# Dense FFN product with joined hi/lo activations, merged split-activation tiles, and zero-padded attention value weights

A Trainium2 kernel in Tile, reviewed for correctness before it was run.

## The reference

~~~python
import math
import jax, jax.numpy as jnp
from jax import lax
import numpy as np
D_MODEL = 1024
BATCH = 1
SEQ = 256
DEPTH = 2
HEAD_DIM = 64
NSA_HEADS = 8
NSA_KV_HEADS = 2
NSA_GROUP = NSA_HEADS // NSA_KV_HEADS
RET_HEADS = 8
CMP_BLOCK = 32
CMP_STRIDE = 16
CMP_HIDDEN = 256
SEL_BLOCK = 64
N_SELECT = 16
N_LOCAL_SEL = 2
WINDOW = 512
Q_BLOCK = 128
RET_CHUNK = 128
D_FF = 3584
N_EXPERTS = 8
TOP_K = 2
PLE_DIM = 256
EPS = 1e-6
NEG_INF = -1e30
BIG = 1e9
N_DENSE = (DEPTH + 1) // 2
N_MOE = DEPTH // 2
NSA_Q_COLS = NSA_HEADS * HEAD_DIM
NSA_KV_COLS = NSA_KV_HEADS * HEAD_DIM
NSA_GATE_COLS = 3 * NSA_HEADS
RET_COLS = RET_HEADS * HEAD_DIM
SPLIT_SIZES = (NSA_Q_COLS,) + (NSA_KV_COLS,) * 6 + (NSA_GATE_COLS,) + (RET_COLS,) * 4
IN_COLS = NSA_Q_COLS + 6 * NSA_KV_COLS + NSA_GATE_COLS + 4 * RET_COLS
MIX_WIDTH = NSA_Q_COLS + RET_COLS
kernel_name = "hybrid_nsa_retention_moe_ple"
def rmsnorm(x, g):
    xf = x.astype(jnp.float32)
    y = xf * lax.rsqrt(jnp.mean(xf * xf, axis=-1, keepdims=True) + EPS)
    return (y * g.astype(jnp.float32)).astype(x.dtype)
def alibi_slopes(n):
    return jnp.exp2(-8.0 * jnp.arange(1, n + 1, dtype=jnp.float32) / n)
def masked_softmax(logits, valid):
    l = jnp.where(valid, logits, NEG_INF)
    m = jnp.max(l, axis=-1, keepdims=True)
    e = jnp.where(valid, jnp.exp(l - m), 0.0)
    return e / jnp.maximum(jnp.sum(e, axis=-1, keepdims=True), 1e-30)
def compress(k, pos, w1, w2):
    b, g, s, d = k.shape
    r = CMP_BLOCK // CMP_STRIDE
    nch = s // CMP_STRIDE
    nc = nch - r + 1
    chunks = k.reshape(b, g, nch, CMP_STRIDE, d)
    w1r = w1.reshape(r, CMP_STRIDE, d, CMP_HIDDEN)
    u = jnp.einsum('bgncd,rcdh->bgnrh', chunks, w1r)
    hid = jnp.einsum('ld,ldh->h', pos, w1)
    for a in range(r):
        hid = hid + u[:, :, a:a + nc, a, :]
    return jnp.einsum('bgnh,hd->bgnd', jax.nn.gelu(hid), w2)
def nsa_mixer(q, kc, vc, ks, vs, kw, vw, gate_logits, cmp_pos, cmp_w1, cmp_w2):
    f32 = jnp.float32
    b, s, _, d = q.shape
    G, R = NSA_KV_HEADS, NSA_GROUP
    q = q.astype(f32) * (d ** -0.5)
    to_bgsd = lambda t: jnp.transpose(t.astype(f32), (0, 2, 1, 3))
    kc, vc, ks, vs, kw, vw = [to_bgsd(t) for t in (kc, vc, ks, vs, kw, vw)]
    k_cmp = compress(kc, cmp_pos[0].astype(f32), cmp_w1[0].astype(f32), cmp_w2[0].astype(f32))
    v_cmp = compress(vc, cmp_pos[1].astype(f32), cmp_w1[1].astype(f32), cmp_w2[1].astype(f32))
    nc = k_cmp.shape[2]
    nsel = s // SEL_BLOCK
    n_pick = min(N_SELECT, nsel)
    cmp_start = jnp.arange(nc) * CMP_STRIDE
    cmp_end = cmp_start + CMP_BLOCK - 1
    sel_start = jnp.arange(nsel) * SEL_BLOCK
    overlap = (jnp.minimum(cmp_start[:, None] + CMP_BLOCK, sel_start[None, :] + SEL_BLOCK)
               > jnp.maximum(cmp_start[:, None], sel_start[None, :])).astype(f32)
    ks_blk = ks.reshape(b, G, nsel, SEL_BLOCK, d)
    vs_blk = vs.reshape(b, G, nsel, SEL_BLOCK, d)
    kw_pad = jnp.pad(kw, ((0, 0), (0, 0), (WINDOW, 0), (0, 0)))
    vw_pad = jnp.pad(vw, ((0, 0), (0, 0), (WINDOW, 0), (0, 0)))
    slopes = alibi_slopes(NSA_HEADS).reshape(G, R)
    gates = jax.nn.sigmoid(gate_logits.astype(f32)).reshape(b, s, 3, G, R)
    gather = jax.vmap(jax.vmap(lambda blocks, ix: blocks[ix]))
    blk = jnp.arange(nsel)
    def block(i):
        t0 = i * Q_BLOCK
        t = t0 + jnp.arange(Q_BLOCK)
        qb = lax.dynamic_slice_in_dim(q, t0, Q_BLOCK, axis=1).reshape(b, Q_BLOCK, G, R, d)
        dist_c = t[:, None] - cmp_end[None, :]
        s_c = jnp.einsum('bqgrd,bgnd->bgrqn', qb, k_cmp)
        p_c = masked_softmax(s_c - slopes[:, :, None, None] * dist_c.astype(f32), dist_c >= 0)
        o_c = jnp.einsum('bgrqn,bgnd->bgrqd', p_c, v_cmp)
        imp = jnp.einsum('bgrqn,nm->bgqm', p_c, overlap)
        back = (t // SEL_BLOCK)[:, None] - blk[None, :]
        forced = (blk[None, :] == 0) | ((back >= 0) & (back < N_LOCAL_SEL))
        score = jnp.where(forced, BIG, jnp.where(back >= 0, imp, -BIG))
        _, idx = lax.top_k(score, n_pick)
        k_pick = gather(ks_blk, idx)
        v_pick = gather(vs_blk, idx)
        pos = idx[..., None] * SEL_BLOCK + jnp.arange(SEL_BLOCK)
        dist_s = t[None, None, :, None, None] - pos
        s_s = jnp.einsum('bqgrd,bgqkld->bgrqkl', qb, k_pick)
        logit_s = (s_s - slopes[None, :, :, None, None, None] * dist_s[:, :, None].astype(f32))
        logit_s = logit_s.reshape(b, G, R, Q_BLOCK, n_pick * SEL_BLOCK)
        valid_s = (dist_s >= 0)[:, :, None].reshape(b, G, 1, Q_BLOCK, n_pick * SEL_BLOCK)
        p_s = masked_softmax(logit_s, valid_s).reshape(b, G, R, Q_BLOCK, n_pick, SEL_BLOCK)
        o_s = jnp.einsum('bgrqkl,bgqkld->bgrqd', p_s, v_pick)
        kwb = lax.dynamic_slice_in_dim(kw_pad, t0, WINDOW + Q_BLOCK, axis=2)
        vwb = lax.dynamic_slice_in_dim(vw_pad, t0, WINDOW + Q_BLOCK, axis=2)
        kpos = t0 - WINDOW + jnp.arange(WINDOW + Q_BLOCK)
        dist_w = t[:, None] - kpos[None, :]
        valid_w = (dist_w >= 0) & (dist_w < WINDOW) & (kpos[None, :] >= 0)
        s_w = jnp.einsum('bqgrd,bgkd->bgrqk', qb, kwb)
        p_w = masked_softmax(s_w - slopes[:, :, None, None] * dist_w.astype(f32), valid_w)
        o_w = jnp.einsum('bgrqk,bgkd->bgrqd', p_w, vwb)
        gb = lax.dynamic_slice_in_dim(gates, t0, Q_BLOCK, axis=1)
        gb = jnp.transpose(gb, (2, 0, 3, 4, 1))[..., None]
        o = gb[0] * o_c + gb[1] * o_s + gb[2] * o_w
        return jnp.transpose(o, (0, 3, 1, 2, 4)).reshape(b, Q_BLOCK, NSA_HEADS * d)
    out = lax.map(block, jnp.arange(s // Q_BLOCK))
    return jnp.transpose(out, (1, 0, 2, 3)).reshape(b, s, NSA_HEADS * d)
def retention(q, k, v, g, gn_gain):
    f32 = jnp.float32
    b, s, h, d = q.shape
    C = RET_CHUNK
    n = s // C
    log_gamma = jnp.log1p(-jnp.exp2(-5.0 - jnp.arange(h, dtype=f32)))
    pos = jnp.arange(C, dtype=f32)
    diff = pos[:, None] - pos[None, :]
    decay_in = jnp.where(diff >= 0, jnp.exp(jnp.maximum(diff, 0.0)[None] * log_gamma[:, None, None]), 0.0)
    xi = jnp.exp((pos + 1.0)[None] * log_gamma[:, None])[..., None]
    zeta = jnp.exp((C - 1.0 - pos)[None] * log_gamma[:, None])[..., None]
    g_chunk = jnp.exp(C * log_gamma)[:, None, None]
    def chunks(t):
        return jnp.transpose(t.astype(f32).reshape(b, n, C, h, d), (1, 0, 3, 2, 4))
    qc, kc, vc = chunks(q), chunks(k) * (d ** -0.5), chunks(v)
    def step(state, inp):
        qi, ki, vi = inp
        inner = jnp.einsum('bhnd,bhmd->bhnm', qi, ki) * decay_in
        o = (jnp.einsum('bhnm,bhme->bhne', inner, vi)
             + jnp.einsum('bhnd,bhde->bhne', qi, state) * xi)
        state = g_chunk * state + jnp.einsum('bhmd,bhme->bhde', ki * zeta, vi)
        return state, o
    state0 = jnp.zeros((b, h, d, d), f32)
    _, o = lax.scan(step, state0, (qc, kc, vc))
    o = jnp.transpose(o, (1, 0, 3, 2, 4)).reshape(b, s, h, d)
    mu = jnp.mean(o, axis=-1, keepdims=True)
    var = jnp.mean(jnp.square(o - mu), axis=-1, keepdims=True)
    o = ((o - mu) * lax.rsqrt(var + EPS)).reshape(b, s, h * d) * gn_gain.astype(f32)
    return (jax.nn.silu(g.astype(f32)).reshape(b, s, h * d) * o).astype(q.dtype)
def swiglu(x, wg, wu, wd):
    return (jax.nn.silu(x @ wg) * (x @ wu)) @ wd
def moe(x, router, wg, wu, wd):
    b, s, dm = x.shape
    xt = x.reshape(-1, dm)
    logits = (xt @ router).astype(jnp.float32)
    top_v, top_i = lax.top_k(logits, TOP_K)
    w = jax.nn.softmax(top_v, axis=-1)
    gate = jnp.sum(jax.nn.one_hot(top_i, N_EXPERTS, dtype=jnp.float32) * w[..., None], axis=1)
    out = jnp.zeros(xt.shape, jnp.float32)
    for e in range(N_EXPERTS):
        out = out + gate[:, e:e + 1] * swiglu(xt, wg[e], wu[e], wd[e]).astype(jnp.float32)
    return out.astype(x.dtype).reshape(b, s, dm)
def setup_inputs(seed: int = 0) -> dict:
    key = jax.random.key(seed)
    k = jax.random.split(key, 21)
    nrm = lambda kk, shape, scale: jax.random.normal(kk, shape, jnp.float32) * scale
    gain = lambda kk, shape: 1.0 + 0.01 * jax.random.normal(kk, shape, jnp.float32)
    return {
        "x": nrm(k[0], (BATCH, SEQ, D_MODEL), 1.0),
        "p": nrm(k[1], (DEPTH, BATCH, SEQ, PLE_DIM), 1.0),
        "w_in": nrm(k[2], (DEPTH, D_MODEL, IN_COLS), D_MODEL ** -0.5),
        "w_out": nrm(k[3], (DEPTH, MIX_WIDTH, D_MODEL), MIX_WIDTH ** -0.5),
        "g_mix": gain(k[4], (DEPTH, D_MODEL)),
        "g_ffn": gain(k[5], (DEPTH, D_MODEL)),
        "g_ple": gain(k[6], (DEPTH, D_MODEL)),
        "g_final": gain(k[7], (D_MODEL,)),
        "cmp_pos": nrm(k[8], (DEPTH, 2, CMP_BLOCK, HEAD_DIM), 0.1),
        "cmp_w1": nrm(k[9], (DEPTH, 2, CMP_BLOCK, HEAD_DIM, CMP_HIDDEN), (CMP_BLOCK * HEAD_DIM) ** -0.5),
        "cmp_w2": nrm(k[10], (DEPTH, 2, CMP_HIDDEN, HEAD_DIM), CMP_HIDDEN ** -0.5),
        "ret_gn": gain(k[11], (DEPTH, RET_COLS)),
        "ffn_gate": nrm(k[12], (N_DENSE, D_MODEL, D_FF), D_MODEL ** -0.5),
        "ffn_up": nrm(k[13], (N_DENSE, D_MODEL, D_FF), D_MODEL ** -0.5),
        "ffn_down": nrm(k[14], (N_DENSE, D_FF, D_MODEL), D_FF ** -0.5),
        "moe_router": nrm(k[15], (N_MOE, D_MODEL, N_EXPERTS), D_MODEL ** -0.5),
        "moe_gate": nrm(k[16], (N_MOE, N_EXPERTS, D_MODEL, D_FF), D_MODEL ** -0.5),
        "moe_up": nrm(k[17], (N_MOE, N_EXPERTS, D_MODEL, D_FF), D_MODEL ** -0.5),
        "moe_down": nrm(k[18], (N_MOE, N_EXPERTS, D_FF, D_MODEL), D_FF ** -0.5),
        "ple_proj": nrm(k[19], (DEPTH, PLE_DIM, D_MODEL), PLE_DIM ** -0.5),
        "ple_gate": nrm(k[20], (DEPTH, D_MODEL, D_MODEL), D_MODEL ** -0.5),
    }
def reference(x, p, w_in, w_out, g_mix, g_ffn, g_ple, g_final, cmp_pos, cmp_w1, cmp_w2, ret_gn,
              ffn_gate, ffn_up, ffn_down, moe_router, moe_gate, moe_up, moe_down, ple_proj, ple_gate):
    b, s, _ = x.shape
    split_points = np.cumsum(SPLIT_SIZES)[:-1].tolist()
    h = x
    for i in range(DEPTH):
        hn = rmsnorm(h, g_mix[i])
        z = hn @ w_in[i]
        (q_n, kc, vc, ks, vs, kw, vw, gl, q_r, k_r, v_r, g_r) = jnp.split(z, split_points, axis=-1)
        kvr = lambda t: t.reshape(b, s, NSA_KV_HEADS, HEAD_DIM)
        rr = lambda t: t.reshape(b, s, RET_HEADS, HEAD_DIM)
        a = nsa_mixer(q_n.reshape(b, s, NSA_HEADS, HEAD_DIM), kvr(kc), kvr(vc), kvr(ks), kvr(vs),
                      kvr(kw), kvr(vw), gl, cmp_pos[i], cmp_w1[i], cmp_w2[i]).astype(h.dtype)
        r = retention(rr(q_r), rr(k_r), rr(v_r), rr(g_r), ret_gn[i])
        h = h + jnp.concatenate([a, r], axis=-1) @ w_out[i]
        hn = rmsnorm(h, g_ffn[i])
        if i % 2 == 0:
            f = swiglu(hn, ffn_gate[i // 2], ffn_up[i // 2], ffn_down[i // 2])
        else:
            f = moe(hn, moe_router[i // 2], moe_gate[i // 2], moe_up[i // 2], moe_down[i // 2])
        h = h + f
        h = h + (p[i] @ ple_proj[i]) * jax.nn.sigmoid(rmsnorm(h, g_ple[i]) @ ple_gate[i])
    return rmsnorm(h, g_final)
_drawn_inputs = setup_inputs
def setup_inputs(seed=0):
    import zlib
    import numpy as np
    out = dict(_drawn_inputs(seed))
    spreads = {}
    factors = {'g_ple': 200.0, 'g_final': 188.901, 'ret_gn': 10.033, 'g_ffn': 5.103, 'cmp_pos': 3.239}
    for name, (base, spread) in spreads.items():
        noise = np.random.default_rng([zlib.crc32(name.encode()), seed]).standard_normal(out[name].shape)
        drawn = base * np.exp(spread * noise) if base else spread * noise
        out[name] = __import__('jax').numpy.asarray(drawn.astype(out[name].dtype))
    for name, factor in factors.items():
        out[name] = (out[name] * factor).astype(out[name].dtype)
    return out
~~~

## The kernel before

This version passed the check below.

Parts that the change does not touch are left out, as marked.

~~~python
from contextlib import ExitStack, nullcontext
import numpy as np
import concourse.bass as bass
import concourse.tile as tile
from concourse import mybir
from concourse._compat import with_exitstack
F32 = mybir.dt.float32
F32R = mybir.dt.float32r
I32 = mybir.dt.int32
AF = mybir.ActivationFunctionType
ALU = mybir.AluOpType
AX = mybir.AxisListType
S, D, FF, NE, PLE = 256, 1024, 3584, 8, 256
DEPTH = 2
KC = D // 128
NT = S // 128
FCH = FF // 512
GRP, UNIT, MORE = 4, 32, 2
NB = 3
FIX = 64
BIG = 1e30
EPS = 1e-6
RAWS, PARTS = 8, 3
def slope(g, r):
    return 2.0 ** -(g * 4 + r + 1)
def shape_constants():
# ... lines 27 to 66 left out
    c["whose"] = np.tile(np.kron(np.eye(GRP), np.ones((UNIT, 1))), (1, 2)).astype(np.float32)
# ... lines 68 to 83 left out
def trunk(ctx: ExitStack, tc: tile.TileContext, a, cst, at, out, stop=None):
# ... lines 85 to 87 left out
    base = ctx.enter_context(tc.tile_pool(name="base", bufs=1))
    rawp = ctx.enter_context(tc.tile_pool(name="rawp", bufs=RAWS))
    hip = ctx.enter_context(tc.tile_pool(name="hip", bufs=PARTS))
    lop = ctx.enter_context(tc.tile_pool(name="lop", bufs=PARTS))
    nrm = ctx.enter_context(tc.tile_pool(name="nrm", bufs=1))
    small = ctx.enter_context(tc.tile_pool(name="small", bufs=2))
    psw = ctx.enter_context(tc.tile_pool(name="psw", bufs=4, space=bass.MemoryType.PSUM))
    psa = ctx.enter_context(tc.tile_pool(name="psa", bufs=4, space=bass.MemoryType.PSUM))
    def bank(n=512):
        w = psw.tile([128, 512], F32, name="w")
        return w
    def acc():
        w = psa.tile([128, 512], F32, name="acc")
        return w
    h = base.tile([128, NT, D], F32, name="h")
    pack = base.tile([128, cst["pack"].shape[1]], F32, name="pack")
    K = {n: pack[:, o0:o1] for n, (o0, o1) in at.items()}
    K["free"] = pack[:, at["qscale"][0]:at["qscale"][0] + 512]
    ident = K["ident"]
    gT = base.tile([128, 128], F32, name="gT")
    tri = base.tile([128, 2, 128], F32R, name="tri")
    one = small.tile([128, 128], F32, name="diag")
# ... lines 110 to 112 left out
    rt = base.tile([128, KC, NE], F32, name="rt")
# ... lines 114 to 120 left out
    def rest_in(N):
# ... lines 122 to 126 left out
        rows = nrm.tile([128, 128], F32, name="junk")
# ... lines 128 to 136 left out
    HALF = slice(0, 512), slice(512, 1024)
    marks = {}
    def load(src, shape, behind=None, parts=1):
        n = shape[0] * shape[1]
        raw = rawp.tile([128, 2048], F32, name="raw")
# ... lines 142 to 146 left out
    def order(i, before):
        if before is not None:
            tc.add_manual_dep(i.ins, before.ins.name,
# ... lines 150 to 154 left out
    def split(raws, shape, behind=()):
        n = shape[0] * shape[1]
        hi = hip.tile([128, 2048], F32R, name="hi")
        lo = lop.tile([128, 2048], F32R, name="lo")
# ... lines 159 to 165 left out
        return tuple(x[:, :n].rearrange("p (a b) -> p a b", b=shape[1]) for x in (hi, lo))
    def weights(src, shape, cuts=2, behind=(), load_behind=None, parts=1):
        raw, _ = load(src, shape, load_behind, parts)
        m = shape[0] * shape[1] // cuts
        return split([raw[:, j * m:(j + 1) * m] for j in range(cuts)], shape, behind)
    def part(w, kk, cols=slice(None)):
        return pair(w, slice(None), kk, cols)
    def mm3(o, l, r, start, stop, skip=False, behind=None):
        order(nc.tensor.matmul(o, l[0], r[0], start=start, stop=False, skip_group_check=skip), behind)
        nc.tensor.matmul(o, l[0], r[1], start=False, stop=False, skip_group_check=skip)
        nc.tensor.matmul(o, l[1], r[0], start=False, stop=stop, skip_group_check=skip)
    def pair(x, *ix):
        return x[0].__getitem__(ix), x[1].__getitem__(ix)
    def rsqrt(v, n):
        x = small.tile([128, n], F32, name="rs_x", bufs=1)
        y = small.tile([128, n], F32, name="rs_y", bufs=1)
        w = small.tile([128, n], F32, name="rs_w", bufs=1)
        it = small.tile([128, n], I32, name="rs_i", bufs=1)
# ... lines 184 to 191 left out
    class Norm:
        def __init__(self, src, late=(True, True), last=False):
            self.last = last
            self.src, self.late, self.due, self.sums = src, late, [[], []], [[], []]
            self.g = nrm.tile([128, D], F32, name="gb")
            self.x = None
            self.ss = small.tile([128, NT, 3], F32, name="ss")
# ... lines 199 to 203 left out
        def part(self, t, c):
            if self.x is None:
                self.x = nrm.tile([128, NT, D], F32, name="xn")
            self.due[t].append(c)
            if self.last:
                return
# ... lines 210 to 214 left out
        def squares(self, t, behind=None):
            for c in self.due[t]:
                n = len(self.sums[t])
                self.sums[t].append(self.ss[:, t, n:n + 1])
                junk = nrm.tile([128, 512], F32, name="junk")[:, 0:c.stop - c.start]
                order(nc.scalar.activation(junk, h[:, t, c], AF.Square, scale=1.0 / 32.0, accum_out=self.sums[t][n]), behind)
            self.due[t] = []
        def begin(self):
            self.hi = nrm.tile([128, KC, S], F32R, name="xhi")
            self.lo = nrm.tile([128, KC, S], F32R, name="xlo")
            return self.hi, self.lo
        def tile(self, t):
            q = slice(t * 128, (t + 1) * 128)
            for b in range(KC // 4):
                p = bank()
                for j in range(4):
                    k = 4 * b + j
                    nc.tensor.transpose(p[:, j * 128:(j + 1) * 128], self.x[:, t, k * 128:(k + 1) * 128], ident)
                pv = p.rearrange("p (k s) -> p k s", k=4)
                ks = slice(4 * b, 4 * b + 4)
                hi = nc.scalar.copy(self.hi[:, ks, q], pv)
                lo = nc.vector.tensor_tensor(self.lo[:, ks, q], pv, self.hi[:, ks, q].bitcast(F32), op=ALU.subtract)
            return ((hi, lo),) * 2
        def factors(self, t, times=(), behind=None):
            self.squares(t, behind)
            x, y, w, v = (small.tile([128, 1], F32, name="r1_" + c) for c in "xywv")
            it = small.tile([128, 1], I32, name="r1_i")
# ... lines 242 to 252 left out
            r = small.tile([128, 1 + len(times)], F32, name=f"r{t}")
# ... lines 254 to 256 left out
    def along(rs):
        p = bank()
        for t in range(NT):
            d = small.tile([128, 128], F32, name="diag")
            nc.vector.tensor_scalar(d, ident, rs[t], None, op0=ALU.mult)
            nc.tensor.matmul(p[:, t * 128:(t + 1) * 128], ones, d, start=True, stop=True)
        R = nrm.tile([128, S], F32, name="R")
        nc.vector.tensor_copy(R, p[:, 0:S])
        return R
    def to_pair(pool, src, shape, name, bufs=None):
        hi = pool.tile(shape, F32R, name=name + "h", bufs=bufs)
        lo = pool.tile(shape, F32R, name=name + "l", bufs=bufs)
        nc.scalar.copy(hi, src)
        nc.vector.tensor_tensor(lo, src, hi.bitcast(F32), op=ALU.subtract)
        return hi, lo
    def accumulate(src, nk, lhs, finish, early=(), ready=(), last=None, behind={}):
        po = [[(c, acc()) for c in HALF] for t in range(NT)]
        c, p = po[-1].pop()
# ... lines 275 to 277 left out
        early = list(early)
        def one(t, c, p, u, kk, w):
            k = 2 * u + kk
            mm3(p, lhs(k, t), part(w, kk, c), start=(k == 0), stop=(k == nk - 1))
# ... lines 282 to 299 left out
        for t in range(NT):
            for c, p in po[t]:
# ... lines 302 to 304 left out
                finish(t, c, p)
    def residual(N, rs=None):
        def finish(t, c, p):
            hs = h[:, t, c]
# ... lines 309 to 316 left out
    def mixer(i, pool, N, after, between, then, first, heads):
        x = N.begin()
        filled = N.tile(0)
# ... lines 320 to 326 left out
        def proj_t(w, jobs):
            for u in range(2):
                for kk in range(4):
                    for o, sl, first in jobs:
                        mm3(o, part(w[u], kk, sl), pair(x, slice(None), 4 * u + kk),
                            start=(u == 0 and kk == 0 and first), stop=(u == 1 and kk == 3), skip=True)
        def proj(w, jobs, us=(0, 1), behind=None):
            for u in us:
                for kk in range(4):
# ... lines 336 to 341 left out
        mn0 = [pool.tile([128, 4, 128], F32R, name=z) for z in ("mnh", "mnl")]
        vr = pool.tile([128, NT, 512], F32, name="vr")
        for t in range(NT):
            o = bank()
            proj(w, [(o, slice(0, 512), t, True)])
            if t == 0:
                between()
                N.tile(1)
# ... lines 350 to 352 left out
        R = along(rs)
# ... lines 354 to 358 left out
        xsb = pool.tile([128, 2, 16, 32], F32, name="xs")
# ... lines 360 to 373 left out
        for br, src in ((2, pk[0]), (1, pk[1])):
            kz[br] = pool.tile([128, 2, S], F32, name=f"kz{br}")
# ... lines 376 to 383 left out
        qT = pool.tile([128, 4, S], F32, name="qT")
# ... lines 385 to 388 left out
        brief = stack.enter_context(tc.tile_pool(name="nsap", bufs=1, reuse_waits="tile"))
        w2 = brief.tile([128, 2, 2, 64], F32, name="w2")
        nc.sync.dma_start(w2, a["cmp_w2"][i].rearrange("v (c p) d -> p v c d", p=128))
        us = []
        for kv in range(2):
            pu = acc()
            wv = a["cmp_w1"][i, kv].rearrange("(j a) d n -> (a d) j n", a=2)
            for u in range(2):
                raw, v = load(wv[:, 8 * u:8 * u + 8, :], (8, 256))
                for jj in range(8):
                    j = 8 * u + jj
                    ct = j % 4
                    nc.tensor.matmul(pu[32 * ct:32 * ct + 32, 0:256], xsb[:, kv, j, :], v[:, jj, :],
                                     start=(j < 4), stop=(j >= 12), tile_position=(0, 32 * ct),
                                     skip_group_check=True)
            b = brief.tile([128, 256], F32, name=f"us{kv}")
            nc.scalar.copy(b, pu[:, 0:256])
            us.append(b)
        w = cols(1536, 280)
        pv = [acc(), acc()]
        jobs = [(pv[t][:, 0:280], slice(0, 280), t, True) for t in range(NT)]
        proj(w, jobs, (0,))
        pt = bank()
        for kv in range(2):
            for c in range(2):
                o = (kv * 2 + c) * 32
                nc.tensor.matmul(pt[:, o:o + 32], us[kv][:, c * 128:(c + 1) * 128], K["comb"], start=True, stop=True)
        hid = brief.tile([128, 2, 2, 32], F32, name="hid")
        nc.scalar.activation(hid.rearrange("p v c n -> p (v c n)"), pt[:, 0:128], AF.Gelu_apprx_tanh)
        proj(w, jobs, (1,))
        vsw = brief.tile([128, NT, 2, 128], F32, name="vsw")
        gates = brief.tile([128, NT, 24], F32, name="gates")
        for t in range(NT):
            nc.vector.tensor_scalar(vsw[:, t].rearrange("p b c -> p (b c)"), pv[t][:, 0:256], rs[t], None, op0=ALU.mult)
            nc.scalar.activation(gates[:, t], pv[t][:, 256:280], AF.Exp, scale=f[t][1])
        nc.vector.tensor_scalar(gates, gates, 1.0, None, op0=ALU.add)
        nc.vector.reciprocal(gates, gates)
        gv = gates.rearrange("p t (b g r) -> p t b r g", b=3, g=2)
        pc = bank()
        for g in range(2):
            for c in range(2):
                nc.tensor.matmul(pc[g * 64:(g + 1) * 64, g * 16:g * 16 + 16], w2[:, 0, c, :],
                                 hid[:, 0, c, g * 16:g * 16 + 16], start=(c == 0), stop=(c == 1),
                                 tile_position=(0, 64 * g))
        kcz = pool.tile([128, 32], F32, name="var")
        nc.vector.memset(kcz, 0.0)
# ... lines 435 to 438 left out
        hr = brief.tile([128, 2, 4, 32], F32, name="hr")
        nc.vector.tensor_copy(hr, hid[:, 1, :, None, :].to_broadcast([128, 2, 4, 32]))
        for c in range(2):
            nc.tensor.matmul(pvr[:, 0:64], hr[:, c].rearrange("p r n -> p (r n)"), w2[:, 1, c, :],
                             start=(c == 0), stop=(c == 1))
        vb = pool.tile([128, 8, 64], F32, name="th")
        nc.vector.tensor_tensor(vb, pvr[:, None, 0:64].to_broadcast([128, 8, 64]),
                                K["vmask"][:, :, None].to_broadcast([128, 8, 64]), op=ALU.mult)
        mns = []
        ps = acc()
# ... lines 449 to 452 left out
        lc = brief.tile([128, NT, 4, 2, 16], F32, name="hr")
# ... lines 454 to 457 left out
        mc = brief.tile([128, 16], F32, name="mc")
# ... lines 459 to 467 left out
        sc = brief.tile([128, 16], F32, name="mc")
# ... lines 469 to 475 left out
        for t in range(NT):
# ... lines 477 to 479 left out
            for bi, br in enumerate((2, 1)):
                for g in range(2):
                    P = brief.tile([128, 4, nk], F32, name="P", bufs=3)
                    mn = small.tile([128, 4], F32, name="mn")
                    sm = small.tile([128, 4], F32, name="sm")
                    for c2 in range(2):
                        pl = acc()
                        plv = pl[:, 0:2 * nk].rearrange("p (j k) -> p j k", j=2)
                        for j in range(2):
                            c = 2 * c2 + j
                            qk = nc.tensor.matmul(plv[:, j], qT[:, c, t * 128:(t + 1) * 128], kz[br][:, g, 0:nk],
                                             start=True, stop=True)
                        for j in range(2):
                            c = 2 * c2 + j
                            nc.vector.tensor_tensor_reduce(P[:, c], plv[:, j], K["dist"][:, 256 - nk:256], slope(g, c),
                                                           3e38, ALU.add, ALU.min, mn[:, c:c + 1])
# ... lines 496 to 498 left out
                    nc.vector.reciprocal(sm, sm)
                    nc.vector.tensor_tensor(sm, sm, gv[:, t, br, :, g], op=ALU.mult)
                    for c in range(4):
                        nc.vector.tensor_scalar(P[:, c], P[:, c], sm[:, c:c + 1], None, op0=ALU.mult)
                    for kc in range(t + 1):
                        pp = acc()
                        for c in range(4):
                            nc.tensor.transpose(pp[:, c * 128:(c + 1) * 128], P[:, c, kc * 128:(kc + 1) * 128], ident)
                        pT = brief.tile([128, 512], F32, name="pT", bufs=2)
                        if (g + kc) % 2:
                            nc.vector.tensor_copy(pT, pp)
                        else:
                            nc.scalar.copy(pT, pp)
                        nc.tensor.matmul(po[g * 64:(g + 1) * 64, :], vsw[:, kc, br - 1, g * 64:(g + 1) * 64], pT,
                                         start=(bi == 0 and kc == 0), stop=False, tile_position=(0, 64 * g),
                                         skip_group_check=True)
            if t == 0:
                ppt = acc()
                for t2 in range(NT):
                    nc.tensor.transpose(ppt[:, t2 * 128:(t2 + 1) * 128], lc[:, t2].rearrange("p c g n -> p (c g n)"), ident)
                pcT = brief.tile([128, NT, 128], F32, name="us0")
                nc.scalar.copy(pcT.rearrange("p t q -> p (t q)"), ppt[:, 0:256])
            for c in range(4):
                nc.tensor.matmul(pov[:, c], vb[:, 2 * c:2 * c + 2].rearrange("p g d -> p (g d)"), pcT[:, t],
                                 start=False, stop=(c == 3), skip_group_check=True)
            mn_ = [pool.tile([128, 4, 128], F32R, name=z) for z in ("kz1", "kz2")] if t else mn0
            nc.scalar.copy(mn_[0], pov)
            nc.vector.tensor_tensor(mn_[1], pov, mn_[0].bitcast(F32), op=ALU.subtract)
            mns.append(mn_)
        stack.close()
        wq = cols(1816, 512)
# ... lines 530 to 532 left out
        qrT = pool.tile([128, 4, S], F32, name="qrT")
        for c2 in range(2):
            nc.scalar.copy(qrT[:, 2 * c2:2 * c2 + 2].rearrange("p c s -> p (c s)"), wb[c2])
        wk = cols(2328, 512)
        wb = [bank(), bank()]
        proj_t(wk, [(wb[c // 2][:, (c % 2) * 256:(c % 2 + 1) * 256], slice(c * 128, (c + 1) * 128), c % 2 == 0)
                    for c in range(4)])
        krT = nrm.tile([128, 4, S], F32, name="gb")
        for c2 in range(2):
            nc.scalar.copy(krT[:, 2 * c2:2 * c2 + 2].rearrange("p c s -> p (c s)"), wb[c2])
        wg_ = cols(2840, 512)
        wb = [bank(), bank()]
# ... lines 545 to 547 left out
        sg = pool.tile([128, NT, 512], F32, name="qT")
        for t in range(NT):
            th = pool.tile([128, 512], F32, name="th")
            nc.scalar.activation(th, wb[t], AF.Tanh, scale=f[t][2])
            nc.vector.scalar_tensor_tensor(sg[:, t], th, 1.0, wb[t], op0=ALU.add, op1=ALU.mult)
        dec = nrm.tile([128, 2048], F32, name="xn")
        nc.sync.dma_start(dec, cst["decay"])
        dv = dec.rearrange("p (s c n) -> p s c n", s=2, c=4)
        A1 = pool.tile([128, 2, 4, 128], F32, name="xs")
# ... lines 557 to 573 left out
        cens = pool.tile([128, NT, 8, 64], F32, name="qrT")
        cen, var = [], pool.tile([128, NT, 8], F32, name="var")
        for t in range(NT):
# ... lines 577 to 584 left out
            mu = small.tile([128, 8], F32, name="mu")
# ... lines 586 to 589 left out
            sq = pool.tile([128, 8, 64], F32, name="th")
# ... lines 591 to 593 left out
        mr_ = [pool.tile([128, 4, S], F32R, name=z) for z in ("vr", "xs")]
        wo = a["w_out"][i].rearrange("(k p) n -> p k n", p=128)
        behind = {}
        prod = accumulate(lambda u: wo[:, 2 * u:2 * u + 2, :], KC,
                            lambda k, t: (pair(mns[t], slice(None), k) if k < 4 else
                                          pair(mr_, slice(None), k - 4, slice(t * 128, (t + 1) * 128))),
                            residual(after()), last=first, behind=behind)
        next(prod)
        next(prod)
        ris = rsqrt(var.rearrange("p t h -> p (t h)"), 8 * NT)
        for t in range(NT):
            ce, ri = cen[t], ris[:, 8 * t:8 * t + 8]
            nc.vector.tensor_scalar(ri, ri, rs[t], f[t][2], op0=ALU.mult, op1=ALU.mult)
            nc.vector.tensor_tensor(ce, ce, ri[:, :, None].to_broadcast([128, 8, 64]), op=ALU.mult)
            cf = ce.rearrange("p h e -> p (h e)")
            normed = nc.vector.tensor_tensor(cf, cf, sg[:, t], op=ALU.mult)
            p = bank()
            for c in range(4):
# ... lines 612 to 614 left out
            for c in range(4):
                g = gT[:, 4 * i + c:4 * i + c + 1]
                nc.scalar.activation(mr_[0][:, c, q], pw[:, c], AF.Copy, scale=g)
                marks[f"mr{t}"] = nc.vector.scalar_tensor_tensor(mr_[1][:, c, q], pw[:, c], g, mr_[0][:, c, q].bitcast(F32),
                                                              op0=ALU.mult, op1=ALU.subtract)
        behind[3] = (None, normed), (None, marks["mr0"])
        for _ in prod:
            pass
    def gate_weights(i, m, u, behind=()):
        wg = a["ffn_gate"][i // 2].rearrange("(k p) n -> p k n", p=128)
        return weights(wg[:, 4 * u:4 * u + 4, m * 512:(m + 1) * 512], (4, 512), 2, behind)
    def dense(i, pool, keep, N, after, first):
        x = N.begin()
        N.tile(0)
        filled = N.tile(1)
        f = i // 2
        wu = a["ffn_up"][f].rearrange("(k p) n -> p k n", p=128)
        wd = a["ffn_down"][f].rearrange("(k p) n -> p k n", p=128)
        def up(m):
            pb = {}
            for nm in "gu":
                pb[nm] = [bank(), bank()]
                for u in range(2):
                    if nm == "u":
                        w = weights(wu[:, 4 * u:4 * u + 4, m * 512:(m + 1) * 512], (4, 512))
                    else:
                        w = first.pop() if first else gate_weights(i, m, u, () if m else filled)
                    for c in range(4):
                        o = pb[nm][c // 2][:, (c % 2) * 256:(c % 2 + 1) * 256]
                        for kk in range(4):
                            mm3(o, part(w, kk, slice(c * 128, (c + 1) * 128)),
                                pair(x, slice(None), 4 * u + kk), start=(u == 0 and kk == 0 and c % 2 == 0),
                                stop=(u == 1 and kk == 3), skip=True)
                if not R:
                    scales()
            hs = []
            for c2 in range(2):
                sg = pool.tile([128, 512], F32, name="fs", bufs=2)
                nc.vector.tensor_tensor(sg.rearrange("p (c s) -> p c s", c=2), pb["g"][c2].rearrange("p (c s) -> p c s", c=2),
                                        R[0][:, None, :].to_broadcast([128, 2, S]), op=ALU.mult)
                nc.scalar.activation(sg, sg, AF.Silu)
                pr = pool.tile([128, 512], F32, name="fp", bufs=2)
                nc.vector.tensor_tensor(pr, sg, pb["u"][c2], op=ALU.mult)
                hs.append(to_pair(pool, pr, [128, 512], "fh", bufs=4))
            return hs
        H, rs, R = {}, [], []
        def scales():
            rs.extend(N.factors(t)[0] for t in range(NT))
            R.append(along(rs))
        def lhs(k, t):
            o = (k % 2) * 256 + t * 128
            return pair(H[k // 4][(k // 2) % 2], slice(None), slice(o, o + 128))
        heads = []
        down = accumulate(lambda u: wd[:, 2 * u:2 * u + 2, :], 4 * FCH, lhs, residual(after(), rs),
                          last=lambda: heads.append(gate_of(i, 0)))
        for m in range(FCH):
            H[m] = up(m)
            if m:
                next(down)
                next(down)
        pp = ple_proj(i, pool, keep)
        for _ in down:
            pass
        return pp, heads
    def ple_proj(i, pool, keep, name="pT", bufs=1, out="pp"):
        pin = nrm.tile([128, NT, PLE], F32, name="junk")
        order(nc.sync.dma_start(pin, a["p"][i, 0].rearrange("(t p) d -> p t d", p=128)), marks.get("late"))
        pb = bank()
        for c in range(2):
            for t in range(NT):
                nc.tensor.transpose(pb[:, c * 256 + t * 128:c * 256 + (t + 1) * 128],
                                    pin[:, t, c * 128:(c + 1) * 128], ident)
        pT = to_pair(pool, pb, [128, 512], name, bufs)
        w = weights(a["ple_proj"][i].rearrange("(k p) n -> p k n", p=128), (2, 1024))
        pp = keep.tile([128, NT, D], F32, name=out)
# ... lines 690 to 697 left out
    def gate_of(i, u):
        wg = a["ple_gate"][i].rearrange("(k p) n -> p k n", p=128)
        return weights(wg[:, 2 * u:2 * u + 2, :], (2, 1024))
    def ple(i, pool, N, pp, finish_h, after, ready, last, names):
        wg = a["ple_gate"][i].rearrange("(k p) n -> p k n", p=128)
        add = None
        if finish_h:
# ... lines 705 to 708 left out
        filled = N.tile(0)
        if add:
            add(1)
        nxt = after()
        rs, turns = [], names
        early = [lambda: N.tile(1), lambda: rs.extend(N.factors(t, (0.5,)) for t in range(NT))]
        def finish(t, c, p):
            turns.append(turns.pop(0))
            g = pool.tile([128, 512], F32, name=turns[-1])[:, 0:c.stop - c.start]
            marks[f"gate{t}"] = nc.scalar.activation(g, p, AF.Tanh, scale=rs[t][1])
            nc.vector.scalar_tensor_tensor(g, g, 1.0, pp[:, t, c], op0=ALU.add, op1=ALU.mult)
            hs = h[:, t, c]
            nc.vector.tensor_tensor(hs, hs, g, op=ALU.add)
            nxt.part(t, c)
        for _ in accumulate(lambda u: wg[:, 2 * u:2 * u + 2, :], KC,
                            lambda k, t: pair(x, slice(None), k, slice(t * 128, (t + 1) * 128)), finish, early, ready, last,
                            {1: () if finish_h else filled}):
            pass
    def moe(i, pool, N, after, aside):
        f = i // 2
        xhi = nrm.tile([128, NT, D], F32R, name="xhi")
        xlo = nrm.tile([128, NT, D], F32R, name="xlo")
        rs = []
        gates = pool.tile([128, NT, NE], F32, name="gate")
        pos = pool.tile([128, NT, NE], F32, name="pos")
        ovi = pool.tile([128, 1], I32, name="ovi")
        pl = [acc()[:, 0:NE] for t in range(NT)]
        sel = pool.tile([128, NT, NE], F32R, name="sel")
        lg = pool.tile([128, NT, NE], F32, name="lg")
        tie = K["tie"].rearrange("p (e f) -> p e f", f=NE)
        for t in range(NT):
            xt = []
            for b in range(KC // 4):
# ... lines 742 to 745 left out
                xt.append(pool.tile([128, 4, 128], F32, name=("H0", "H1", "H2", "sm")[2 * t + b]))
                marks["xt"] = nc.scalar.copy(xt[b].rearrange("p j s -> p (j s)"), p)
            for k in range(KC):
                nc.tensor.matmul(pl[t], xt[k // 4][:, k % 4], rt[:, k, :], start=(k == 0), stop=(k == KC - 1))
            rs.append(N.factors(t)[0])
        cmp = pool.tile([128, NT, 3, NE, NE], F32, name="H0")
        for t in range(NT):
            marks["lg"] = nc.vector.tensor_scalar(lg[:, t], pl[t], rs[t], None, op0=ALU.mult)
            c1, c2, rk = cmp[:, t, 0], cmp[:, t, 1], cmp[:, t, 2, 0]
            mine = lg[:, t, :, None].to_broadcast([128, NE, NE])
            other = lg[:, t, None, :].to_broadcast([128, NE, NE])
            nc.vector.tensor_tensor(c1, other, mine, op=ALU.is_gt)
            nc.vector.tensor_tensor(c2, other, mine, op=ALU.is_equal)
            nc.vector.tensor_tensor(c2, c2, tie, op=ALU.mult)
            nc.vector.tensor_tensor(c1, c1, c2, op=ALU.add)
# ... lines 761 to 768 left out
        beyond_own = pool.tile([128, NT, NE], F32, name="own2")
# ... lines 770 to 773 left out
        q = pool.tile([128, 5, NE], F32, name="units")
        need, ahead, end, cap, left = (q[:, j] for j in range(5))
        count_of, spos = (pool.tile([128] + n + [NE], F32, name=z) for n, z in (([], "count"), ([NT], "spos")))
        over = pool.tile([128, NE, GRP], F32, name="over")
# ... lines 778 to 780 left out
        part = pool.tile([128, NE // GRP, GRP, GRP], F32, name="over2")
# ... lines 782 to 785 left out
        dpos = pool.tile([128, NT, NE], F32, name="dpos")
# ... lines 787 to 789 left out
        def experts_of_units():
            nc.vector.tensor_copy(count_of, pc)
            nc.vector.tensor_tensor(end, ahead, need, op=ALU.add)
            who = pool.tile([128, NE // GRP, MORE, GRP - 1], F32, name="who")
# ... lines 794 to 797 left out
            eid = pool.tile([128, NE // GRP, MORE], I32, name="eid")
# ... lines 799 to 811 left out
        def beyond():
# ... lines 813 to 815 left out
            most = pool.tile([128, 1], F32, name="most")
# ... lines 817 to 820 left out
        def weigh():
            gate = gates
            mx = pool.tile([128, NT], F32, name="mx")
# ... lines 824 to 832 left out
        def select(g):
            sm = xp.tile([128, NT, 3, 128], F32R, name="sm")
# ... lines 835 to 842 left out
            hit = xp.tile([128, NT, n, GRP], F32, name="hit")
# ... lines 844 to 850 left out
            return [g, sm, None, None, xp.tile([128, KC, 3, 128], F32, name="xg"), [], None]
        def factors(G):
            g, sm = G[:2]
            G[2] = gs = xp.tile([128, 3, 2], F32, name="gs", bufs=2)
            gr = xp.tile([128, NT, GRP + 1], F32, name="gr", bufs=2)
# ... lines 856 to 863 left out
            own = xp.tile([128, 3, GRP], F32, name="own", bufs=2)
            mask = xp.tile([128, 2, GRP], F32, name="mask", bufs=2)
# ... lines 866 to 874 left out
        def back(G):
            sm = G[1]
            G[3] = sT = xp.tile([128, 4, S], F32R, name="sT")
# ... lines 878 to 895 left out
        RING = RAWS + 2 * PARTS
        def stretch(src):
            return held.pop(0) if held else fetch(src)
        def fetch(src):
# ... lines 900 to 904 left out
            else:
# ... lines 906 to 908 left out
                else:
                    pool_, name = ((hip, "hi"), (lop, "lo"))[(n - RAWS) // PARTS]
                    raw = pool_.tile([128, 2048], F32R, name=name).bitcast(F32)
                    marks["load"] = nc.sync.dma_start(raw, src.rearrange("p e n -> p (e n)"))
            return raw.rearrange("p (a b) -> p a b", a=GRP)
        WIDE = 512, 512, 256
        def unit_weights(g, w):
            two = [xp.tile([128, 512], F32, name=f"wu{u}", bufs=2) for u in range(MORE)]
# ... lines 917 to 927 left out
        def column(src, G, m, new, ahead=None):
            P = [new() for b in range(3)]
            xg = G[4]
            for k in range(KC):
                w = stretch(src[G[0], m, k])
                if G[0] == 0 and m == 1 and "late" not in marks:
                    marks["late"] = marks["load"]
                if ahead is not None and k + 1 < KC:
                    ahead(k + 1)
                quad(G[0], P, xg[:, k], w, k == 0, k == KC - 1)
            return P
        def turn(H):
            hT = xp.tile([128, 4, 3, 128], F32, name="hT")
            for b in range(3):
# ... lines 942 to 944 left out
                if b < 2:
                    nc.scalar.copy(hT[:, :, b], p.rearrange("p (c s) -> p c s", c=4))
                    continue
                for half in range(2):
                    v = p[:, 0:256].rearrange("p (c s) -> p c s", c=2)[:, :, None, half * 64:half * 64 + 64]
                    nc.scalar.copy(hT[:, 2 * half:2 * half + 2, b].rearrange("p c (w s) -> p c w s", w=2),
                                   v.to_broadcast([128, 2, 2, 64]))
            return hT
        def down(G, m, hT, Y, n, new):
            P = [new() for b in range(3)]
            for c in range(4):
                w = stretch(wd[G[0], m, n, c])
                quad(G[0], P, hT[:, c], w, c == 0, c == 3)
            hi, lo = None, []
            if m == FCH - 1:
                hi = nrm.tile([128, 2048], F32R, name=("xhi", "xlo")[n])
                if n == 0:
                    G[6] = xp.tile([128, 4, 512], F32R, name=("pp", "xg")[G[0]])
            for b in range(3):
                y = Y[b][:, n * WIDE[b]:(n + 1) * WIDE[b]]
                if m:
                    nc.vector.tensor_tensor(y, P[b][:, 0:WIDE[b]], y, op=ALU.add)
                else:
                    nc.scalar.copy(y, P[b][:, 0:WIDE[b]])
                if hi is not None:
                    z = hi[:, 512 * b:512 * b + WIDE[b]]
                    nc.scalar.copy(z, y)
                    lo.append(G[6][:, 2 * n + b] if b < 2 else hi[:, 1280:1536])
                    nc.vector.tensor_tensor(lo[b], y, z.bitcast(F32), op=ALU.subtract)
            if hi is not None:
                G[5].append((hi, lo))
        def scatter(G, t, n, p):
            hi, lo = G[5][n]
            q = slice(t * 128, (t + 1) * 128)
            for b in range(2):
                nc.tensor.matmul(p, G[3][:, b, q], hi[:, 512 * b:512 * b + 512], start=(b == 0), stop=False,
                                 skip_group_check=True)
                nc.tensor.matmul(p, G[3][:, b, q], lo[b], start=False, stop=False, skip_group_check=True)
            for half in range(2):
                o = p[:, half * 256:half * 256 + 256]
                nc.tensor.matmul(o, G[3][:, 2 + half, q], hi[:, 1024:1280], start=False, stop=False, skip_group_check=True)
                nc.tensor.matmul(o, G[3][:, 2 + half, q], lo[2], start=False, stop=True, skip_group_check=True)
            return p
        def settle(t, n, p):
            hs = h[:, t, n * 512:(n + 1) * 512]
            nc.vector.tensor_tensor(hs, p, hs, op=ALU.add)
        def spill(base):
            one = xp.tile([128, NT, 128], F32R, name="sm")
            st = nrm.tile([128, S], F32R, name="R")
            gs = xp.tile([128, 3, 2], F32, name="gs", bufs=2)
            xg = nrm.tile([128, 2, KC, 128], F32R, name="xn")
            raw = nrm.tile([128, 512], F32, name="junk")
            wt = xp.tile([128, 5, 512], F32R, name="xg")
            sg = xp.tile([128, 2048], F32, name="pp")[:, 0:512]
# ... lines 999 to 1001 left out
            gr = xp.tile([128, NT, 2], F32, name="gr", bufs=2)
# ... lines 1003 to 1059 left out
        G = select(0)
# ... lines 1061 to 1063 left out
        Ys = xp.tile([128, 5 * 512], F32, name="Y")
        Y = [Ys[:, 0:D], Ys[:, D:2 * D], Ys[:, 2 * D:]]
        spare = [xp.tile([128, 2048], F32, name="pp"), Ys[:, 0:2048]]
        late = [nrm.tile([128, 2048], F32, name="xn")]
# ... lines 1068 to 1071 left out
        for g in range(NE // GRP):
            for m in range(FCH):
                first, final = g + m == 0, g + 1 == NE // GRP and m + 1 == FCH
                if m == 0 and g:
# ... lines 1076 to 1081 left out
                    G = select(g)
# ... lines 1083 to 1098 left out
                H = [xp.tile([128, 512], F32, name=f"H{b}") for b in range(3)]
# ... lines 1100 to 1135 left out
    rows = []
    def later(key, src, late=(True, True), last=False):
        def make():
            box[key] = Norm(src, late, last).gains()
# ... lines 1140 to 1142 left out
    for i in range(DEPTH):
        with tc.tile_pool(name="mixp", bufs=1, reuse_waits="tile") as pool:
# ... lines 1145 to 1153 left out
        with ExitStack() as ctx1:
            def open_pool(name):
                return ctx1.enter_context(tc.tile_pool(name=name, bufs=1, reuse_waits="tile"))
            if i % 2 == 0:
                keep = open_pool("keep")
                with tc.tile_pool(name="ffnp", bufs=1, reuse_waits="tile") as pool:
# ... lines 1160 to 1175 left out
    N = box["mix"]
# ... lines 1177 to 1190 left out
def arrays_of(inputs):
    a = {n: np.ascontiguousarray(v) for n, v in inputs.items()}
    o = np.cumsum((0, 512) + (128,) * 6 + (24,) + (512,) * 4)
    q, kc, vc, ks, vs, kw, vw, gl, qr, kr, vr, gr = (a["w_in"][:, :, o[j]:o[j + 1]] for j in range(12))
    q = q.reshape(DEPTH, D, 2, 4, 64).transpose(0, 1, 3, 2, 4).reshape(DEPTH, D, 512)
    a["w_in"] = np.concatenate((vr, kw, ks, kc, vc, q, vs, vw, gl, qr, kr, gr), axis=2)
    w = a["w_out"].copy()
    w[:, :512] = a["w_out"][:, :512].reshape(DEPTH, 2, 4, 64, D).transpose(0, 2, 1, 3, 4).reshape(DEPTH, 512, D)
    a["w_out"] = w
    for n in ("moe_gate", "moe_up"):
        v = a[n].reshape(-1, NE // GRP, GRP, KC, 128, FCH, 512)
        a[n] = np.ascontiguousarray(v.transpose(0, 1, 5, 3, 4, 2, 6)[0])
    v = a["moe_down"].reshape(-1, NE // GRP, GRP, FCH, 4, 128, 2, 512)
    a["moe_down"] = np.ascontiguousarray(v.transpose(0, 1, 3, 6, 4, 5, 2, 7)[0])
    return a
def build(nc, a, stop=None):
    feed = {}
    def dram(name, v):
        feed[name] = v
        return nc.dram_tensor(name, v.shape, mybir.dt.from_np(v.dtype), kind="ExternalInput").ap()
# ... lines 1211 to 1213 left out
    out = nc.dram_tensor("out_y", (1, S, D), F32, kind="ExternalOutput").ap()
# ... lines 1215 to 1217 left out
def kernel(**inputs):
    import concourse.bacc as bacc
    from concourse.bass_utils import run_bass_kernel_spmd
    nc = bacc.Bacc("TRN2", target_bir_lowering=False, num_devices=1, dynamic_dma_scratch_size=1024)
    feed = build(nc, arrays_of(inputs))
    r = run_bass_kernel_spmd(nc, [feed], core_ids=[0])
    return r.results[0]["out_y"]
~~~

## The change

The hi and lo halves of the split normalized activations move into one tile, so the dense FFN can stream both as a single 512-column moving operand against each hi weight. The lo weight then needs only a 256-column pass over the hi activations, and the two PSUM halves are added on evacuation. The FFN gate and up weights are repacked on the host so each load is one contiguous 256-column block over the full contraction. In attention, the values are padded with zeros per KV group so the PV product writes all 128 output partitions without a tile position.

~~~diff
--- before.py
+++ after.py
@@ -219,10 +219,10 @@
                 junk = nrm.tile([128, 512], F32, name="junk")[:, 0:c.stop - c.start]
                 order(nc.scalar.activation(junk, h[:, t, c], AF.Square, scale=1.0 / 32.0, accum_out=self.sums[t][n]), behind)
             self.due[t] = []
         def begin(self):
-            self.hi = nrm.tile([128, KC, S], F32R, name="xhi")
-            self.lo = nrm.tile([128, KC, S], F32R, name="xlo")
+            self.both = nrm.tile([128, KC, 2, S], F32R, name="xhl")
+            self.hi, self.lo = self.both[:, :, 0], self.both[:, :, 1]
             return self.hi, self.lo
         def tile(self, t):
             q = slice(t * 128, (t + 1) * 128)
             for b in range(KC // 4):
@@ -415,12 +415,16 @@
                 nc.tensor.matmul(pt[:, o:o + 32], us[kv][:, c * 128:(c + 1) * 128], K["comb"], start=True, stop=True)
         hid = brief.tile([128, 2, 2, 32], F32, name="hid")
         nc.scalar.activation(hid.rearrange("p v c n -> p (v c n)"), pt[:, 0:128], AF.Gelu_apprx_tanh)
         proj(w, jobs, (1,))
-        vsw = brief.tile([128, NT, 2, 128], F32, name="vsw")
+        vsw = brief.tile([128, NT, 2, 2, 128], F32, name="vsw")
+        nc.gpsimd.memset(vsw, 0.0)
         gates = brief.tile([128, NT, 24], F32, name="gates")
         for t in range(NT):
-            nc.vector.tensor_scalar(vsw[:, t].rearrange("p b c -> p (b c)"), pv[t][:, 0:256], rs[t], None, op0=ALU.mult)
+            for g in range(2):
+                c = slice(64 * g, 64 * g + 64)
+                nc.vector.tensor_scalar(vsw[:, t, :, g, c], pv[t][:, 0:256].rearrange("p (b c) -> p b c", b=2)[:, :, c],
+                                        rs[t], None, op0=ALU.mult)
             nc.scalar.activation(gates[:, t], pv[t][:, 256:280], AF.Exp, scale=f[t][1])
         nc.vector.tensor_scalar(gates, gates, 1.0, None, op0=ALU.add)
         nc.vector.reciprocal(gates, gates)
         gv = gates.rearrange("p t (b g r) -> p t b r g", b=3, g=2)
@@ -508,10 +512,9 @@
                         if (g + kc) % 2:
                             nc.vector.tensor_copy(pT, pp)
                         else:
                             nc.scalar.copy(pT, pp)
-                        nc.tensor.matmul(po[g * 64:(g + 1) * 64, :], vsw[:, kc, br - 1, g * 64:(g + 1) * 64], pT,
-                                         start=(bi == 0 and kc == 0), stop=False, tile_position=(0, 64 * g),
+                        nc.tensor.matmul(po, vsw[:, kc, br - 1, g], pT, start=(bi == 0 and g == 0 and kc == 0), stop=False,
                                          skip_group_check=True)
             if t == 0:
                 ppt = acc()
                 for t2 in range(NT):
@@ -619,43 +622,48 @@
                                                               op0=ALU.mult, op1=ALU.subtract)
         behind[3] = (None, normed), (None, marks["mr0"])
         for _ in prod:
             pass
-    def gate_weights(i, m, u, behind=()):
-        wg = a["ffn_gate"][i // 2].rearrange("(k p) n -> p k n", p=128)
-        return weights(wg[:, 4 * u:4 * u + 4, m * 512:(m + 1) * 512], (4, 512), 2, behind)
+    def gate_weights(i, m, c2, behind=()):
+        return weights(a["ffn_gate"][i // 2, m, c2], (KC, 256), 2, behind)
     def dense(i, pool, keep, N, after, first):
         x = N.begin()
         N.tile(0)
         filled = N.tile(1)
         f = i // 2
-        wu = a["ffn_up"][f].rearrange("(k p) n -> p k n", p=128)
         wd = a["ffn_down"][f].rearrange("(k p) n -> p k n", p=128)
+        def product(w):
+            out = []
+            for c in range(2):
+                p = bank()
+                o = p.rearrange("p (h s) -> p h s", h=2)
+                q = slice(c * 128, (c + 1) * 128)
+                for k in range(KC):
+                    nc.tensor.matmul(p, w[0][:, k, q], N.both[:, k].rearrange("p h s -> p (h s)"), start=(k == 0), stop=False, skip_group_check=True)
+                    nc.tensor.matmul(o[:, 0], w[1][:, k, q], x[0][:, k], start=False, stop=(k == KC - 1),
+                                     skip_group_check=True)
+                out.append(o)
+            return out
         def up(m):
-            pb = {}
-            for nm in "gu":
-                pb[nm] = [bank(), bank()]
-                for u in range(2):
-                    if nm == "u":
-                        w = weights(wu[:, 4 * u:4 * u + 4, m * 512:(m + 1) * 512], (4, 512))
-                    else:
-                        w = first.pop() if first else gate_weights(i, m, u, () if m else filled)
-                    for c in range(4):
-                        o = pb[nm][c // 2][:, (c % 2) * 256:(c % 2 + 1) * 256]
-                        for kk in range(4):
-                            mm3(o, part(w, kk, slice(c * 128, (c + 1) * 128)),
-                                pair(x, slice(None), 4 * u + kk), start=(u == 0 and kk == 0 and c % 2 == 0),
-                                stop=(u == 1 and kk == 3), skip=True)
+            hs = []
+            for c2 in range(2):
+                pg = product(first.pop() if first else gate_weights(i, m, c2, () if m or c2 else filled))
                 if not R:
                     scales()
-            hs = []
-            for c2 in range(2):
                 sg = pool.tile([128, 512], F32, name="fs", bufs=2)
-                nc.vector.tensor_tensor(sg.rearrange("p (c s) -> p c s", c=2), pb["g"][c2].rearrange("p (c s) -> p c s", c=2),
-                                        R[0][:, None, :].to_broadcast([128, 2, S]), op=ALU.mult)
-                nc.scalar.activation(sg, sg, AF.Silu)
                 pr = pool.tile([128, 512], F32, name="fp", bufs=2)
-                nc.vector.tensor_tensor(pr, sg, pb["u"][c2], op=ALU.mult)
+                for v, w in ((sg, pg), (pr, None)):
+                    if w is None:
+                        w = product(weights(a["ffn_up"][f, m, c2], (KC, 256)))
+                    for c in range(2):
+                        t = pool.tile([128, 256], F32, name="half", bufs=2)
+                        nc.scalar.copy(t, w[c][:, 1])
+                        nc.vector.tensor_tensor(v[:, c * 256:(c + 1) * 256], w[c][:, 0], t, op=ALU.add)
+                    if v is sg:
+                        nc.vector.tensor_tensor(sg.rearrange("p (c s) -> p c s", c=2), sg.rearrange("p (c s) -> p c s", c=2),
+                                                R[0][:, None, :].to_broadcast([128, 2, S]), op=ALU.mult)
+                        nc.scalar.activation(sg, sg, AF.Silu)
+                nc.vector.tensor_tensor(pr, sg, pr, op=ALU.mult)
                 hs.append(to_pair(pool, pr, [128, 512], "fh", bufs=4))
             return hs
         H, rs, R = {}, [], []
         def scales():
@@ -725,10 +733,10 @@
                             {1: () if finish_h else filled}):
             pass
     def moe(i, pool, N, after, aside):
         f = i // 2
-        xhi = nrm.tile([128, NT, D], F32R, name="xhi")
-        xlo = nrm.tile([128, NT, D], F32R, name="xlo")
+        xhl = nrm.tile([128, 2, NT, D], F32R, name="xhl")
+        xhi, xlo = xhl[:, 0], xhl[:, 1]
         rs = []
         gates = pool.tile([128, NT, NE], F32, name="gate")
         pos = pool.tile([128, NT, NE], F32, name="pos")
         ovi = pool.tile([128, 1], I32, name="ovi")
@@ -956,11 +964,11 @@
                 w = stretch(wd[G[0], m, n, c])
                 quad(G[0], P, hT[:, c], w, c == 0, c == 3)
             hi, lo = None, []
             if m == FCH - 1:
-                hi = nrm.tile([128, 2048], F32R, name=("xhi", "xlo")[n])
                 if n == 0:
-                    G[6] = xp.tile([128, 4, 512], F32R, name=("pp", "xg")[G[0]])
+                    G[6] = xp.tile([128, 4, 512], F32R, name=("pp", "xg")[G[0]]), nrm.tile([128, 2, 2048], F32R, name="xhl")
+                hi = G[6][1][:, n]
             for b in range(3):
                 y = Y[b][:, n * WIDE[b]:(n + 1) * WIDE[b]]
                 if m:
                     nc.vector.tensor_tensor(y, P[b][:, 0:WIDE[b]], y, op=ALU.add)
@@ -968,9 +976,9 @@
                     nc.scalar.copy(y, P[b][:, 0:WIDE[b]])
                 if hi is not None:
                     z = hi[:, 512 * b:512 * b + WIDE[b]]
                     nc.scalar.copy(z, y)
-                    lo.append(G[6][:, 2 * n + b] if b < 2 else hi[:, 1280:1536])
+                    lo.append(G[6][0][:, 2 * n + b] if b < 2 else hi[:, 1280:1536])
                     nc.vector.tensor_tensor(lo[b], y, z.bitcast(F32), op=ALU.subtract)
             if hi is not None:
                 G[5].append((hi, lo))
         def scatter(G, t, n, p):
@@ -1199,8 +1207,11 @@
     a["w_out"] = w
     for n in ("moe_gate", "moe_up"):
         v = a[n].reshape(-1, NE // GRP, GRP, KC, 128, FCH, 512)
         a[n] = np.ascontiguousarray(v.transpose(0, 1, 5, 3, 4, 2, 6)[0])
+    for n in ("ffn_gate", "ffn_up"):
+        v = a[n].reshape(-1, KC, 128, FCH, 2, 256)
+        a[n] = np.ascontiguousarray(v.transpose(0, 3, 4, 2, 1, 5))
     v = a["moe_down"].reshape(-1, NE // GRP, GRP, FCH, 4, 128, 2, 512)
     a["moe_down"] = np.ascontiguousarray(v.transpose(0, 1, 3, 6, 4, 5, 2, 7)[0])
     return a
 def build(nc, a, stop=None):
~~~

## The check

The check is the build for the chip, then a run in the instruction-level simulator with its race detector on. The run must end, and the outputs must be finite and agree with the reference within bounds. The ways it can end:

A. it passes
B. a data race: two accesses to the same memory (SBUF, PSUM or DRAM) that nothing orders, a PSUM bank conflict among them
C. a semaphore race: a wait that different increments can meet, or an increment or clear that is not ordered with a wait and can change what the wait sees
D. deadlock or hang: instructions wait on each other for ever, whether the build finds the cycle, the simulator stops, or the run times out
E. NaN or inf turns up in an output or on the way
F. wrong values: finite, but they differ from the reference by more than the check allows
G. a read of memory that was never written or still holds another tile's data, or an access out of bounds
H. the build refuses the kernel: no space, an operand or instruction that the hardware rules do not allow, or a check of the builder such as low-precision accumulation
I. the chip stops the program with an error

## The review, before the run

**Dense product, the largest rewrite.**
- `N.both[:, k]` is `[128, 2, 256]` and contiguous, so the flattened moving operand has 512 columns and fills one PSUM bank.
- Half 0 collects `w_hi·x_hi + w_lo·x_hi`; half 1 collects `w_hi·x_lo`. Their sum is the three terms of `mm3`.
- `start=(k == 0)` is on the 512-wide matmul, so it clears and overwrites the whole bank before `o[:, 0]` accumulates.
- Half 1 never gets its own `stop`. The flag has no hardware effect and `skip_group_check=True` is set. `pov[:, c]` with `stop=(c == 3)` already left columns unstopped in the passing version.

**PSUM collisions.** `nc.scalar.copy(t, w[c][:, 1])` reads half 1 while the last PE write goes to half 0 of the same bank. By byte range alone they would be unordered. Tile tracks dependencies by bank, so the copy waits for that matmul. The DVE add reads `w[c][:, 0]` only after `t` exists, so ACT and DVE do not meet in the bank. The add has one PSUM input and one SBUF input, which is legal.

**Slots.** Each product takes two of the four `psw` banks, and `along` takes one more. `pg` is drained without needing `R`, so no bank is held in a cycle. The four `psa` banks belong to `down`, as before. Weights stay at four per `m`, each consumed at once, against three hi and three lo slots. `half` has two buffers and each is freed by the following add.

**Weight layout.** The reshape `(1, 8, 128, 7, 2, 256)` transposed by `(0,3,4,2,1,5)` gives `[1, 7, 2, 128, 8, 256]`. Indexing `[f, m, c2]` yields `[p, k, n]`, matching shape `(KC, 256)` and 2048 elements. Feature `m*512 + c2*256 + c*128` lands at `v[:, c*256:...]` of `hs[c2]`, which is what `lhs` expects. A preloaded `first` made with index 0 now means `c2 = 0` and is popped for `c2 = 0`.

**Merged `xhl`.**
- The size is 16 KiB, replacing two 8 KiB tags, so `nrm` does not grow.
- `N.tile(0)` and `N.tile(1)` write every hi and lo column before the dense read.
- In MoE `down`, the tile is taken at `n == 0` and both `n` slices live in it; columns 0–1535 are written and only those are read.
- The new hazard is coarser release: the first hi write now waits for readers of both old halves. A cycle needs a reader of the old lo half that depends on that hi write. A gather would read hi and lo into one sum, and `scatter` of the earlier group comes well before. In `ple`, `N.tile(0)` already needed both old slots. No cycle found, although part of the group loop is not shown.

**Attention values.**
- `vsw` is `[128, NT, 2, 2, 128]`; the memset covers all of it and the DVE writes overlap it, so Tile orders Pool before DVE.
- The `[128, 2, 64]` shapes agree. `br - 1` still selects vs or vw.
- Group `g` fills columns `64g..64g+63`; the other columns add exact zeros to finite `pT`.
- One start at `bi == 0 and g == 0 and kc == 0` covers all four quadrants. A second start at `g == 1` would have wiped group 0's written bits, but there is none.
- The later `pov` matmuls accumulate on top, as before.

**SBUF.** `vsw` grows from 2 to 4 KiB and `half` adds 2 KiB. The visible mixer tags come to about 51 KiB above the permanent pools, while the MoE tags come to about 60 KiB, so the peak should be unchanged. Hidden tags make this an estimate.

**Numerics.** The same three products are summed in a slightly different order. `R` still scales only the gate, and `residual(after(), rs)` scales the result.

The least trusted place is the `xhl` slot handover around the MoE groups, followed by the mixer's space.

A 79%, B 3%, C 1%, D 5%, E 1%, F 3%, G 2%, H 5%, I 1%

Forecast: A.

## The result

The version passed the check. It also gave the right result on a Trainium2 chip.

## Which parts matter

Each of these was run through the same check:

- the change without its part at lines 419 to 513 (from `vsw = brief.tile([128, NT, 2, 128], F32, name="vsw")`) of the kernel before: passed the check
- the change without its part at lines 631 to 730 (from `wu = a["ffn_up"][f].rearrange("(k p) n -> p k n", p=128)`) of the kernel before: was refused by the build ("ValueError: Input dims and shape must have the same length. input_dims = [["k", "p"], ["n"]], input_shape = [7, 2, 128, 8, 256] /   line 1227, in kernel: feed = build(nc, arrays_of(inputs)) /   line 1221, in build: trunk(tc, args, cst, at, out, stop=stop)")

## Why

**Dense product.** `N.both[:, k].rearrange("p h s -> p (h s)")` streams 2 × 256 = 512 contiguous columns, exactly one fp32 bank.
- The 512-wide matmul carries `start=(k == 0)` and is issued before the first matmul into `o[:, 0]`, so the whole bank is opened before anything accumulates in it.
- Half 0 ends as `w_hi·x_hi + w_lo·x_hi` and half 1 as `w_hi·x_lo`. Their sum is what `mm3` produced.
- If the 256-wide matmul carried the start flag instead, it would clear the bank's bits behind the wide one. At k = 0, half 0 would lose `w_hi·x_hi`, and half 1's first term would be overwritten at k = 1.

**Joining the halves.** `nc.scalar.copy(t, w[c][:, 1])` moves one half to SBUF, and the VectorE add then takes one PSUM operand and `t`. The add depends on `t`, so ScalarE's read of that bank precedes VectorE's read. Tile's same-bank tracking also makes the copy wait for the last matmul, although that matmul writes the other half. The tempting slip is to add both halves straight from PSUM. The Trainium skill, "PSUM — Partial Sum Buffer", says VectorE then reads the second PSUM input as zeros with no error (not run).

**Host layout.** The transpose `(0, 3, 4, 2, 1, 5)` yields `[1, 7, 2, 128, 8, 256]`, and `[f, m, c2]` gives `[p, k, n]` for `(KC, 256)`. The run that put back lines 631 to 730, the old body of `dense` with its `ffn_up` rearrange among them, was refused: `input_dims = [["k", "p"], ["n"]], input_shape = [7, 2, 128, 8, 256]`. The old rearrange cannot read the new array, so layout and loads must move together. That run says nothing about the numerics of the new product.

**Attention values.** The trips run bi, then g, then kc. The only start is at `bi == 0 and g == 0 and kc == 0`, and that matmul writes all 128 partitions.
- Keeping the old `bi == 0 and kc == 0` would start again at g = 1. The zero columns of `vsw[:, kc, br - 1, 1]` would then overwrite group 0's partitions, losing its first-branch sum (not run).
- Leaving out `nc.gpsimd.memset(vsw, 0.0)` would feed the array bytes that nothing wrote for this tile; the simulator fills never-written memory with NaN and refuses most reads of bytes that still belong to an earlier tile (not run).
- The run without this part passed. The old form therefore works both with and without the rest of the change, which does not need this part; the new form without the rest was not run.

**Merged `xhl`.** The three users in the diff request 4096 words per partition, or 16 KiB: `[KC, 2, S]`, `[2, NT, D]` and `[2, 2048]`.
- In MoE `down`, the tile is created once at `n == 0`, and `hi = G[6][1][:, n]` reuses it at n = 1. Creating it on each `n` with one slot would ask for the slot while `G[5]` still names the first tile, which `scatter` reads later.
- Columns 0–1279 hold `hi` and 1280–1535 hold `lo[2]`. `scatter` reads nothing beyond them.
- Release is coarser than before, since the first `hi` write now waits for readers of both old halves. The passing build shows no slot cycle.

**Not settled.** The lines that place the gathers and scatters between groups are not printed, so the exact distance from a cycle cannot be counted. SBUF headroom is shown only by the build accepting the kernel. How `first` is filled is also left out. No run isolates the `xhl` merge.

## On a chip

This version also gave the right result on a Trainium2 chip, so the question is closed for that run. On silicon PSUM status bits persist from earlier kernels, and a collision of two engines in one bank and quadrant ends with status 1004, as the Trainium skill's "PSUM — Partial Sum Buffer" states. The code answers the first with a start flag on the first matmul of the two rewritten accumulations, and the second, in the dense product, with the copy's wait for the last matmul and the dependency from the ScalarE copy to the VectorE add.

## The review in hindsight

The forecast was right. The deciding steps were the bank arithmetic for the dense product ("clears and overwrites the whole bank before `o[:, 0]` accumulates") and the start count in attention ("A second start at `g == 1` would have wiped group 0's written bits, but there is none"). It also checked that the add has "one PSUM input and one SBUF input" and worked the host transpose through to `[p, k, n]`.

Its least trusted place, the `xhl` handover, was fairly chosen. For `ple` it argued that `N.tile(0)` already wrote both old tiles, so the passing earlier version already waited for both slots there, though not both before the first `hi` write. For the MoE groups it could only argue by likelihood and said so; the build decided it. No real flaw stands out. The SBUF totals were offered as an estimate, and the build's acceptance is the only evidence for them.

## What to carry to other kernels

When several narrow accumulations become one wide one, recount the start flags: while sums in a bank and quadrant are open, check that no start follows the one on the first matmul issued there, because a later start clears their written bits and the next matmul overwrites them instead of adding (the Trainium skill, "PSUM — Partial Sum Buffer"). When two PSUM halves must be added, move one to SBUF first and check that every VectorE instruction has at most one PSUM tensor input. When a host array is repacked, change every device load of it in the same step; here the old rearrange on the new shape was refused by the build. When two single-slot tiles are merged, look for any reader of either old half that must run after the first write of the new tile.
